# A change to a kernel

A Trainium2 kernel in raw Bass. Each change is traced through the code before it is run; then its result is given, and at the end why.

## The inputs

From the reference program:

~~~python
D_MODEL = 1024
BATCH = 1
SEQ = 512
DEPTH = 1
DEC_BATCH = 8
DEC_SEQ = 1
PAST_LEN = 4096
PAGE_SIZE = 128
MIX_WIDTH = D_MODEL
POOL_WIDTH = MIX_WIDTH // 2
POOL_GROUPS = 4
POOL_GROUP_DIM = POOL_WIDTH // POOL_GROUPS
POOL_WINDOWS = (2, 4, 8, 16)
POOL_BUF = max(POOL_WINDOWS) - 1
MLSTM_WIDTH = MIX_WIDTH - POOL_WIDTH
MLSTM_HEADS = 4
MLSTM_HEAD_DIM = MLSTM_WIDTH // MLSTM_HEADS
MLSTM_CHUNK = 64
N_MEM = 256
CA_HEADS = 4
CA_HEAD_DIM = D_MODEL // CA_HEADS
N_GROUPS = 4
EXPERTS_PER_GROUP = 4
N_EXPERTS = N_GROUPS * EXPERTS_PER_GROUP
TOP_K = 2
D_EXPERT = D_MODEL // 4
ALPHA = (2 * DEPTH) ** 0.25
BETA = (8 * DEPTH) ** -0.25
LN_EPS = 1e-5
GATE_OFF = POOL_WIDTH + 4 * MLSTM_WIDTH
IN_COLS = GATE_OFF + 2 * MLSTM_HEADS
kernel_name = "hymba_pool_mlstm_memxattn_hmoe_step"
F32 = jnp.float32
~~~

The reference program's inputs, by name, type and shape:

~~~text
x_prompt: float32 [1, 512, 1024]
x_sample: float32 [8, 1, 1024]
mem_prompt: float32 [1, 256, 1024]
cache_pool: float32 [1, 8, 15, 512]
state_mlstm_C: float32 [1, 8, 4, 128, 128]
state_mlstm_n: float32 [1, 8, 4, 128]
state_mlstm_m: float32 [1, 8, 4]
cache_mem_k: float32 [1, 8, 256, 4, 256]
cache_mem_v: float32 [1, 8, 256, 4, 256]
emb_ln_g: float32 [1024]
emb_ln_b: float32 [1024]
w_in: float32 [1, 1024, 2568]
b_i: float32 [1, 4]
b_f: float32 [1, 4]
pool_w: float32 [1, 4, 128, 128]
pool_scale: float32 [1, 512]
mlstm_norm_g: float32 [1, 512]
w_out: float32 [1, 1024, 1024]
ln1_g: float32 [1, 1024]
ln1_b: float32 [1, 1024]
ca_wq: float32 [1, 1024, 1024]
ca_wk: float32 [1, 1024, 1024]
ca_wv: float32 [1, 1024, 1024]
ca_wo: float32 [1, 1024, 1024]
ln2_g: float32 [1, 1024]
ln2_b: float32 [1, 1024]
w_gr: float32 [1, 1024, 4]
b_gr: float32 [1, 4]
w_er: float32 [1, 1024, 16]
b_er: float32 [1, 16]
w_gate: float32 [1, 16, 1024, 256]
w_up: float32 [1, 16, 1024, 256]
w_down: float32 [1, 16, 256, 1024]
ln3_g: float32 [1, 1024]
ln3_b: float32 [1, 1024]
~~~

## The kernel

This version passes the check below. Parts that the changes do not touch are left out, as marked.

~~~python
import numpy as np
import concourse.bass as bass
from concourse import mybir
from contextlib import ExitStack
F32 = mybir.dt.float32
BF16 = mybir.dt.bfloat16
U32 = mybir.dt.uint32
I32 = mybir.dt.int32
ALU = mybir.AluOpType
ACT = mybir.ActivationFunctionType
AX = mybir.AxisListType.X
D = 1024
NP_, NS = 512, 8
NTOK = NP_ + NS
TR = 128
NT = 5
SAMPLES = 3
# ... lines 18 to 21 left out
KC = D // 128
# ... lines 23 to 27 left out
NE, NG, EG = 16, 4, 4
DE = 256
C = 128
# ... lines 31 to 54 left out
LW = 3
# ... lines 56 to 59 left out
COLS = 396 + 128
# ... lines 61 to 63 left out
BIG = -3.0e38
NOROW = 4095
def rows_of(t):
    return NS if t == SAMPLES else TR
# ... lines 68 to 84 left out
        for n, lane, count, rank in PASS[p]:
# ... lines 86 to 96 left out
def layer_kernel(nc, a, o):
    (o_xp, o_xs, o_ppool, o_pC, o_pn, o_pm, o_pmk, o_pmv, o_spool, o_sC, o_sn, o_sm) = o
    ctx = ExitStack()
    with ctx:
        def sb(name, shape, dt=F32):
            return ctx.enter_context(nc.sbuf_tensor(name, shape, dt))
        def sem(name):
            return ctx.enter_context(nc.semaphore(name))
# ... lines 105 to 118 left out
        con = sb("con", [128, COLS])
# ... lines 120 to 142 left out
        ps = [ctx.enter_context(nc.psum_tensor(f"ps{i}", [128, 512], F32)) for i in range(8)]
        RING_A, RING_D, MBANK = ps[0:3], ps[3:6], ps[6:8]
        ident = con[:, 0:128]
        invc = con[:, 256:320].rearrange("p (g c) -> p g c", g=4)
        def view(lo, n, pat=None, **kw):
# ... lines 148 to 167 left out
        memn = view(16878, 2048, "p (m d) -> p m d", m=2)
# ... lines 169 to 183 left out
        xturn = view(9376, NT * D, "p (t k q) -> p t k q", t=NT, k=KC)
        xg = view(6304, 3072, "p (s d) -> p s d", s=3)
        picks = view(6304, NT * C, "p (t c) -> p t c", t=NT)
        slots16 = con[:, 396:396 + C]
# ... lines 188 to 213 left out
        rt = smp[0:TR, 0:NT * 100].rearrange("p (t c) -> p t c", t=NT)
        lgT = smp[:, 512:512 + 2 * TR].rearrange("p (b c) -> p b c", b=2)
        Mb16 = sb("Mb16", [TR, NT, NE], BF16)
        dst = sb("dst", [TR, 2, NT], U32)
        tokg = smp[0:TR, 1024:1024 + 2 * LW * NT].rearrange("p (t k w) -> p t k w", t=NT, k=2)
        lists = smp[0:C, 1056:1056 + LW * NE].rearrange("p (e w) -> p e w", w=LW)
        list1 = smp[0:C, 1106:1106 + LW]
        flag = sb("flag", [1, 1], I32)
        turn = smp[0:1, 1001:1005]
        part3 = smp[:, 0:2 * NT].rearrange("p (t q) -> p t q", t=NT)
        mean3, square3 = smp[:, 16:16 + NT], smp[:, 24:24 + NT]
        sortc = smp[:, 2304:2304 + SORTC]
        lists2 = smp[:, 2400:2400 + LW * KCOL].rearrange("p (n w) -> p n w", w=LW)
        idx2 = smp[:, 2446:2446 + KCOL].bitcast(U32)
        chosen = smp[0:1, 2462:2462 + NSORT].bitcast(I32)
        eps = sb("eps", [128, 1])
        act_full, act_free, dve_full, dve_free = sem("act_full"), sem("act_free"), sem("dve_full"), sem("dve_free")
# ... lines 231 to 237 stand in the diff
        x3_centred, x3_scaled, last_ready, x_out, half_out = [sem(s) for s in ("x3_centred", "x3_scaled", "last_ready", "x_out", "half_out")]
        var_ready, rstd_ready = sem("var_ready"), sem("rstd_ready")
        out_done, beta_out = sem("out_done"), sem("beta_out")
        mk_out, mv_out, mask_out = sem("mk_out"), sem("mv_out"), sem("mask_out")
# ... lines 242 to 260 left out
        rt_act, rt_dve = sem("rt_act"), sem("rt_dve")
        mask_ready, dst_ready, lst_zero, lst_out, idx_in = [sem(s) for s in ("mask_ready", "dst_ready", "lst_zero", "lst_out", "idx_in")]
# ... lines 263 to 271 left out
        sortc_in, chosen_ready, idx2_ready, pick_known = [sem(s) for s in ("sortc_in", "chosen_ready", "idx2_ready", "pick_known")]
# ... lines 273 to 276 left out
        x3_in = [sem(f"x3_in{t}") for t in range(NT)]
# ... lines 278 to 314 left out
        def _(pe):
            na, nd = [0], [0]
            def bank_a():
                k = na[0]
                na[0] += 1
                if k >= 3:
                    pe.wait_ge(act_free, k - 2)
                return RING_A[k % 3]
            def bank_d():
                k = nd[0]
                nd[0] += 1
                if k >= 3:
                    pe.wait_ge(dve_free, k - 2)
                return RING_D[k % 3]
            mm = nc.tensor.matmul
# ... lines 330 to 333 left out
            def contract(out, lhs, rhs, n=KC):
                for k in range(n):
                    last = mm(out, lhs(k), rhs(k), start=(k == 0), stop=(k == n - 1))
                return last
            def project(name, cts, src=xT, groups=GRP):
                w = use_block(name)
                for ct in cts:
                    for c0, cn in groups:
                        bk = bank_a()
                        last = contract(bk[:, 0:cn], lambda k: w[:, k, ct * 128:ct * 128 + 128],
# ... lines 344 to 361 stand in the diff
                        else:
                            use_block(name)
                    last = mm(bk[:, :], memT[:, k, m * 128:m * 128 + 128], w[:, k, :], start=(k == 0), stop=(k == KC - 1))
                last.then_inc(act_full, 1)
                used[BI[name]] = (act_full, na[0])
                at["memory", name, m] = na[0]
            def transpose_cache():
                pe.wait_ge(cache_in, 16)
                bk = bank_d()
                n = NS * NPOOL
                for g in range(4):
                    last = nc.tensor.transpose(bk[:, g * n:g * n + n], cache[:, g * 128:g * 128 + 128], ident[0:n, 0:n])
                last.then_inc(dve_full, 1)
            def transpose_keys(m):
                pe.wait_ge(act_free, at["memory", "wk1", m])
                for q in range(2):
                    bk = bank_a()
                    for k in range(4):
                        last = nc.tensor.transpose(bk[:, k * 128:k * 128 + 128], mkn[:, m, (4 * q + k) * 128:(4 * q + k + 1) * 128], ident)
                    last.then_inc(act_full, 1)
            def transpose_x(t, ready, nth=None):
                pe.wait_ge(ready, t + 1 if nth is None else nth + 1)
                n = rows_of(t)
                for q in range(2):
                    bk = bank_a()
                    for k in range(4):
# ... lines 388 to 397 stand in the diff
            transpose_keys(0)
            memory_block("wv0", 1)
            transpose_keys(1)
            transpose_x(0, x0_ready)
            memory_block("wv1", 0)
            for t in (1, 2, 3):
                transpose_x(t, x0_ready)
            memory_block("wv1", 1)
            transpose_cache()
# ... lines 407 to 412 stand in the diff
                    for g in range(4):
                        k = 2 * g + j
                        last = mm(bk[32 * g:32 * g + 32, 0:cn], wg[:, 8 * k:8 * k + 32], xT[:, k, c0:c0 + cn], start=(j == 0), stop=(j == 1))
                last.then_inc(act_full, 1)
            gate_parts = na[0]
            project("q", range(1))
            pe.wait_ge(act_free, gate_parts)
            for c0, cn in GRP:
                bk = bank_a()
                mm(bk[0:36, 0:cn], con[:, 340:376], parts[:, c0:c0 + cn], start=True, stop=True).then_inc(act_full, 1)
            project("q", range(1, 4))
            project("k", range(4))
            qk_groups = na[0]
            w = use_block("v")
            for t in range(NQT):
                bk = bank_d()
                contract(bk[:, :], lambda k: xT[:, k, t * TR:t * TR + TR], lambda k: w[:, k, :]).then_inc(dve_full, 1)
            bk = bank_d()
# ... lines 431 to 443 left out
            nc.tensor.transpose(bk[0:NS, 44:48], frow[:, NP_:NTOK], ident[0:4, 0:4]).then_inc(dve_full, 1)
# ... lines 445 to 459 left out
            def scores(h):
                for t in range(NQT):
                    bk = bank_d()
                    mm(bk[:, 0:NP_ - t * TR], kT[:, h, t * TR:t * TR + TR], qT[:, h, t * TR:NP_], start=True, stop=True).then_inc(dve_full, 1)
# ... lines 464 to 528 left out
            for i, g in enumerate((2, 3, 1, 0)):
                pe.wait_ge(dif_done, i + 1)
                for c0, cn in GRP:
                    bk = bank_a()
                    mm(bk[:, 0:cn], poolw[:, g, :], uT[:, g, PADC + c0:PADC + c0 + cn], start=True, stop=True).then_inc(act_full, 1)
# ... lines 534 to 556 left out
            banks = []
            for name in WO:
                banks.append(bank_d())
                w = use_block(name)
                for k in (4, 5, 6, 2, 3, 1, 0):
                    if k == 2:
                        pe.wait_ge(act_free, na[0])
# ... lines 564 to 567 left out
            for name, bk in zip(WO, banks):
                w = wring[:, BI[name] % WR]
                mm(bk[0:TR, :], mixT[:, KC - 1, 0:TR], w[:, KC - 1, :], start=False, stop=True).then_inc(dve_full, 1)
# ... lines 571 to 591 left out
            pe.wait_ge(act_free, at["x2 rows", 2])
# ... lines 593 to 596 left out
            pe.wait_ge(act_free, na[0])
            project("wq0", range(4), groups=GRP[1:2])
            project("wq1", range(4), groups=GRP[1:2])
            pe.wait_ge(act_free, na[0])
# ... lines 601 to 607 left out
            pe.wait_ge(act_free, na[0])
# ... lines 609 to 669 left out
            def transpose_context():
                pe.wait_ge(ctx_copied, 1)
                bk = bank_a()
                for ec in range(2):
                    last = nc.tensor.transpose(bk[:, ec * 256:ec * 256 + 128], ctxs[:, ec * 128:ec * 128 + 128], ident)
                last.then_inc(act_full, 1)
                at["sample context"] = na[0]
            def router(t):
                n = rows_of(t)
                bk = bank_a()
                for j in range(2):
                    for g in range(4):
                        k = 2 * g + j
                        last = mm(bk[32 * g:32 * g + 32, 0:n], wr[:, 20 * k:20 * k + 32], xT[:, k, START[t]:START[t] + n], start=(j == 0), stop=(j == 1))
                last.then_inc(act_full, 1)
                at["router", t] = na[0]
            def router_rows(t, bk=None):
                n = rows_of(t)
                pe.wait_ge(act_free, at["router", t])
                bk = bk or bank_d()
                mm(bk[0:n, 0:20], lgT[:, t % 2, 0:n], con[:, 376:396], start=True, stop=True).then_inc(dve_full, 1)
                at.setdefault(("router rows", t), nd[0])
# ... lines 692 to 699 stand in the diff
                                  start=(i == 0), stop=(i == min(t, NT - 1)))
# ... lines 701 to 714 stand in the diff
                    mm(bank[:, 0:336], ident, con[:, 0:336], start=True, stop=True)
            pe.wait_ge(act_free, contexts_early)
            WC = ("wc0", "wc1")
            rows_project(0, WC, ctxT)
            transpose_sample_scores()
            rows_project(1, WC[0:1], ctxT)
            transpose_sample_probs()
            transpose_x(0, x2_ready)
            rows_project(1, WC[1:2], ctxT, lambda: sample_context((0, 1, 2)))
            pe.wait_ge(act_free, at["x2 rows", 0])
# ... lines 725 to 728 left out
            transpose_x(1, x2_ready)
            sample_context((3, 4, 5))
            pe.wait_ge(act_free, at["x2 rows", 1])
            router(1)
            logits_bank = bank_d()
            at["router rows", 1] = nd[0]
# ... lines 735 to 738 left out
            count_choices(0)
            transpose_context()
            def samples_between():
                pe.wait_ge(act_free, at["sample context"])
                rows_samples(WC, ctxT)
            rows_project(4, WC[0:1], ctxT, samples_between)
# ... lines 745 to 771 stand in the diff
            def turn_rows(p):
                if p > 1:
                    pe.wait_ge(xgT_act, p)
                    pe.wait_ge(xgT_dve, p - 1)
                pe.wait_ge(xg_in[p % 3], 16 * -(-p // 3))
                for q in range(2):
                    for j in range(4):
                        kk = 4 * q + j
                        last = nc.tensor.transpose(ps[q][:, j * C:j * C + C], xg[:, p % 3, kk * 128:kk * 128 + 128], ident)
                    last.then_inc(xgT_full, 1)
            def columns(p):
                if len(PASS[p]) == 1:
                    return [(PASS[p][0][0] % WS, 0, C)]
# ... lines 785 to 849 left out
            for i, t in enumerate(LAST_NORM[1:]):
                pe.wait_ge(x3_in[t], 16)
                for q in range(2):
                    for c in range(2):
                        last = mm(ps[2 * i + q][:, :], ident, y_rows[:, t, c, q * 512:q * 512 + 512], start=(c == 0), stop=(c == 1))
                    last.then_inc(sum_full, 1)
        @block.sync
        def _(sp):
# ... lines 858 to 867 left out
                sp.dma_start(kvr[:, n % 3], kv_src[n].rearrange("(m p) h e -> p m (h e)", p=128)).then_inc(kv_in[n % 3], 16)
            def gate_up_load(e, n):
                s = n % WS
                sp.dma_start(gu[s][:, 0], one_expert(gate_w, e)).then_inc(gu_in[s], 16)
# ... lines 872 to 881 stand in the diff
                sp.dma_start(xn[:, t, :], xp[START[t]:START[t] + TR, :]).then_inc(x_in, 16)
            sp.dma_start(xn[0:NS, SAMPLES, :], a["x_sample"][:, 0, :]).then_inc(x_in, 16)
            sp.dma_start(gb[:, 0, :], a["emb_ln_g"].partition_broadcast(128)).then_inc(emb_in, 16)
            sp.dma_start(gb[:, 1, :], a["emb_ln_b"].partition_broadcast(128)).then_inc(emb_in, 16)
            block_load(2)
            sp.dma_start(cache, a["cache_pool"][0].rearrange("b r c -> (b r) c")).then_inc(cache_in, 16)
# ... lines 888 to 937 left out
            with sp.If(over > 0):
                sp.wait_ge(gu_full, NPASS)
                sp.wait_ge(lst_out, 16 * 2 * NT)
# ... lines 941 to 943 left out
                with sp.Fori(0, NE) as e:
# ... lines 945 to 948 left out
                    for c in range(NCH):
# ... lines 950 to 953 left out
                        sp.dma_start(list1.bitcast(U32).unsqueeze(1), lst_e[c * C:c * C + C, bass.ds(e, 1), :]).then_inc(ov_idx, 16)
                sp.wait_ge(ov_go, NE * NCH + 1)
# ... lines 956 to 960 left out
            sp.dma_start(o_xs.rearrange("b one d -> (b one) d"), y_rows[0:NS, SAMPLES, 0, :]).then_inc(x_out, 16)
# ... lines 962 to 977 left out
        def _(act):
            nf = [0]
            steps = [0]
            A = nc.scalar.activation
            def full():
                k = nf[0]
                nf[0] += 1
                act.wait_ge(act_full, k + 1)
                return RING_A[k % 3]
            def link(ins):
# ... lines 988 to 997 stand in the diff
                A(dstn[:, m, hf * 512:hf * 512 + 512], bk[:, :], ACT.Copy).then_inc(act_free, 1)
                act.wait_ge(act_free, nf[0])
                out = (o_pmk if name == "k" else o_pmv)[0, 0].rearrange("(m p) h e -> p m (h e)", p=128)
                act.dma_start(out[:, m, hf * 512:hf * 512 + 512], dstn[:, m, hf * 512:hf * 512 + 512]).then_inc(mk_out if name == "k" else mv_out, 16)
            def take_keys(m):
                for q in range(2):
                    bk = full()
                    A(mkT[:, 4 * q:4 * q + 4, m * 128:m * 128 + 128], bk[:, :].rearrange("p (k c) -> p k c", k=4), ACT.Copy).then_inc(act_free, 1)
            def take_x(t):
                n = rows_of(t)
                for q in range(2):
                    bk = full()
# ... lines 1010 to 1033 left out
            act.wait_ge(small_in, 16 * 13)
# ... lines 1035 to 1038 left out
            act.wait_ge(act_free, nf[0])
# ... lines 1040 to 1044 left out
            A(trow[:, 0:NP_], trow[:, 0:NP_], ACT.Exp, scale=-1.0).then_inc(rows_act, 1)
# ... lines 1046 to 1064 left out
            def take_og(cts):
                for ct in cts:
                    for c0, cn in GRP:
                        bk = full()
                        A(sgT[:, ct, c0:c0 + cn], bk[:, 0:cn], ACT.Exp, scale=-1.0).then_inc(act_free, 1)
            def finish_og(cts):
                act.wait_ge(act_free, nf[0])
                x = sgT[:, cts[0]:cts[1] + 1, :]
                link(A(x, x, ACT.Ln, bias=1.0))
                A(x, x, ACT.Exp, scale=-1.0).then_inc(sig_done, 1)
# ... lines 1075 to 1077 left out
            A(sg8[:, 20:24], sg8[:, 8:12], ACT.Exp, scale=-1.0).then_inc(sgate_exp, 1)
# ... lines 1079 to 1128 left out
            for n in range(NQ):
                bk = full()
                act.wait_ge(nmax_done, n + 1)
                A(Er[:, n % 4, :], bk[:, 0:NM], ACT.Exp, bias=mx4[:, n % 4:n % 4 + 1], accum_out=mx4[:, 4 + n % 4:5 + n % 4]).then_inc(act_free, 1)
# ... lines 1133 to 1141 left out
            A(Es, RING_D[(at["sample scores"] - 1) % 3][0:32, 0:NM], ACT.Exp, bias=mx4[0:32, 0:1], accum_out=mx4[0:32, 4:5]).then_inc(s_exp, 1)
            def take_router(t):
                n = rows_of(t)
                bk = full()
                if t >= 2:
                    act.wait_ge(dve_full, at["router rows", t - 2])
                A(lgT[:, t % 2, 0:n], bk[:, 0:n], ACT.Identity, bias=colv[:, 10:11]).then_inc(act_free, 1)
            def route_exp(n):
                r = rt[0:rows_of(n), n, :]
                act.wait_ge(rt_dve, 2 * n + 1)
                A(r[:, 20:24], r[:, 20:24], ACT.Exp, accum_out=r[:, 92:93]).then_inc(rt_act, 1)
                act.wait_ge(rt_dve, 2 * n + 2)
                A(r[:, 93:94], r[:, 93:94], ACT.Exp).then_inc(rt_act, 1)
# ... lines 1155 to 1161 left out
            def turn_x(t):
                n = rows_of(t)
                act.wait_ge(x2_ready, t + 1)
                A(xturn[0:n, t], xn[0:n, t, :].rearrange("p (q k) -> p k q", k=KC), ACT.Copy).then_inc(x2_turned, 1)
                act.wait_ge(x2_turned, t + 1)
                act.dma_start(x2_d[START[t]:START[t] + n, :], xturn[0:n, t].rearrange("p k q -> p (k q)")).then_inc(x2_out, 16)
# ... lines 1168 to 1174 left out
            route_exp(0)
# ... lines 1176 to 1178 left out
            route_exp(1)
            take_sample_context()
            take_sample_rows(cross_rows)
            at["cross rows"] = nf[0]
# ... lines 1183 to 1185 left out
            take_x(SAMPLES)
            route_exp(2)
            take_router(SAMPLES)
            turn_x(SAMPLES)
# ... lines 1190 to 1197 stand in the diff
                A(xgT[:, p % 3, 0:4, :], ps[0][:, :].rearrange("p (k c) -> p k c", k=4), ACT.Copy).then_inc(xgT_act, 1)
            def expert_exp(p):
                act.wait_ge(gu_full, p + 1)
                if p > 0:
                    act.wait_ge(hh_ready, p)
                A(sgm, GU[p % 2][:, 0:DE], ACT.Exp, scale=-1.0).then_inc(sgm_ready, 1)
            def expert_hidden(p):
                act.wait_ge(hT_full, p + 1)
                A(hT[:, p % 2], HT[p % 2][:, 0:2 * C].rearrange("p (f c) -> p f c", f=2), ACT.Copy).then_inc(hT_ready, 1)
            def expert_out(p):
# ... lines 1208 to 1211 left out
                A(ysb[:, p % 3, 0:512], ps[4][:, :], ACT.Copy, scale=entry(p)[:, 1:2]).then_inc(y_act, 1)
            act.wait_ge(x2_out, 16 * NT)
            for q in range(2):
                act.wait_ge(xgT_full, q + 1)
                last = A(xgT[:, 0, 4 * q:4 * q + 4, :], ps[6 + q][:, :].rearrange("p (k c) -> p k c", k=4), ACT.Copy)
# ... lines 1217 to 1233 left out
            with act.If(over > 0):
                act.wait_ge(y_full, NPASS)
                with act.Fori(0, NE * NCH) as n:
                    act.wait_ge(ov_pe, n * 4 + MULTIPLIED)
                    A(sgm, GU[0][:, 0:DE], ACT.Exp, scale=-1.0).then_inc(ov_sg, 1)
# ... lines 1239 to 1244 left out
            for i, t in enumerate(LAST_NORM):
# ... lines 1246 to 1248 left out
                A(squares[0:n, :], xn[0:n, t, :], ACT.Square, bias=mean3[0:n, t:t + 1], accum_out=square3[0:n, t:t + 1]).then_inc(x3_square, 1)
# ... lines 1250 to 1259 left out
        def _(dve):
            V = nc.vector
            nf = [0]
            steps = [0]
            def full():
                k = nf[0]
                nf[0] += 1
                dve.wait_ge(dve_full, k + 1)
                return RING_D[k % 3]
            def link(ins):
                steps[0] += 1
                ins.then_inc(dve_step, 1)
                dve.wait_ge(dve_step, steps[0])
# ... lines 1273 to 1297 left out
            dve.wait_ge(x_in, 80)
# ... lines 1299 to 1307 left out
            dve.wait_ge(con_in, 16)
# ... lines 1309 to 1335 left out
            dve.wait_ge(dve_free, nf[0])
# ... lines 1337 to 1340 left out
            V.tensor_tensor(sg8[:, 16:20], sg8[:, 24:28], sg8[:, 8:12], ALU.subtract).then_inc(sgate_dif, 1)
# ... lines 1342 to 1356 left out
            dve.wait_ge(dve_free, nf[0])
# ... lines 1358 to 1416 left out
            def pool_diff(g):
# ... lines 1418 to 1430 left out
                V.scalar_tensor_tensor(us, csum[:, g, :], 1.0 / w, us, ALU.mult, ALU.subtract).then_inc(dif_done, 1)
# ... lines 1432 to 1463 left out
            def take_logits(t):
                bk = full()
                n = rows_of(t)
                V.tensor_copy(rt[0:n, t, 0:20], bk[0:n, 0:20]).then_inc(dve_free, 1)
            def residual(t, signal, between=(), meanwhile=None):
                for q in range(2):
                    if q == 1:
                        for step in between:
                            step()
                    bk = full()
                    x = xn[:, t, q * 512:q * 512 + 512]
                    V.scalar_tensor_tensor(x, x, ALPHA, bk[:, :], ALU.mult, ALU.add).then_inc(dve_free, 1)
                    dve.wait_ge(dve_free, nf[0])
                    if q == 0:
                        statistics(t, 0)
                norm(t, signal, first_known=True, meanwhile=meanwhile)
            def residual_samples(rows, signal):
                dve.wait_ge(act_free, at[rows])
                x = xn[0:NS, SAMPLES, :]
                link(V.scalar_tensor_tensor(x, x, ALPHA, mixed_rows if rows == "mixed rows" else cross_rows, ALU.mult, ALU.add))
                norm(SAMPLES, signal)
            dve.wait_ge(gb_in, 32)
# ... lines 1486 to 1492 left out
            dve.wait_ge(dve_free, nf[0])
# ... lines 1494 to 1514 left out
            def finish_probs(n):
                dve.wait_ge(act_free, at["attend", n])
                s = n % 4
                V.reciprocal(mx4[:, 8 + s:9 + s], mx4[:, 4 + s:5 + s]).then_inc(inv_done, 1)
            def sample_scores(b):
                dve.wait_ge(kq_done, b + 1)
                V.tensor_reduce(sS[:, :, 4 * b:4 * b + 4], kvr[:, b % 3].rearrange("p m (h e) -> p m h e", h=4), AX, ALU.add).then_inc(k_used, 1)
# ... lines 1522 to 1532 left out
            for n in range(NQ):
                k = at["attend", n] - 1
                dve.wait_ge(act_full, k + 1)
                V.tensor_reduce(mx4[:, n % 4:n % 4 + 1], RING_A[k % 3][:, 0:NM], AX, ALU.max, negate=True).then_inc(nmax_done, 1)
# ... lines 1537 to 1547 left out
            def sample_softmax():
                bk = full()
                assert nf[0] == at["sample scores"]
                V.tensor_reduce(mx4[0:32, 0:1], bk[0:32, 0:NM], AX, ALU.max, negate=True).then_inc(s_nmax, 1)
                dve.wait_ge(s_exp, 1)
                V.reciprocal(mx4[0:32, 8:9], mx4[0:32, 4:5]).then_inc(dve_free, 1)
                dve.wait_ge(dve_free, nf[0])
# ... lines 1555 to 1562 left out
            def routing(n):
                rows = rows_of(n)
# ... lines 1565 to 1567 left out
            def choose(n):
                rows, r, one = routing(n)
                gmax, m1, m2, acc, first = one["gmax"], one["m1"], one["m2"], one["acc"], one["first"]
                g, e16, gx, og, o1, o2, ein = [r[:, lo:hi] for lo, hi in ((0, 4), (4, 20), (20, 24), (24, 28), (28, 32), (32, 36), (36, 40))]
                O1, O2, tmp = [r[:, lo:lo + 16].rearrange("p (g j) -> p g j", g=NG) for lo in (40, 56, 72)]
                group = og.unsqueeze(2).broadcast_to([rows, NG, EG])
                by_expert = lambda x: x.unsqueeze(1).broadcast_to([rows, NG, EG])
                rank = con[0:rows, 336:340]
                link(V.tensor_reduce(gmax, g, AX, ALU.max))
                V.tensor_scalar(gx, g, gmax, None, ALU.subtract).then_inc(rt_dve, 1)
# ... lines 1578 to 1585 left out
                link(V.scalar_tensor_tensor(ein, o1, BIG, ein, ALU.mult, ALU.add))
                link(V.tensor_reduce(m2, ein, AX, ALU.max))
                V.tensor_scalar(one["xx"], m2, m1, None, ALU.subtract).then_inc(rt_dve, 1)
                link(V.scalar_tensor_tensor(o2, ein, m2, rank, ALU.is_equal, ALU.mult))
                link(V.tensor_reduce(first, o2, AX, ALU.max))
                link(V.tensor_scalar(o2, o2, first, None, ALU.is_equal))
                V.scalar_tensor_tensor(O1, group, acc, by_expert(o1), ALU.is_equal, ALU.mult)
                link(V.scalar_tensor_tensor(O2, group, acc, by_expert(o2), ALU.is_equal, ALU.mult))
                V.tensor_tensor(Mb16[0:rows, n, :], r[:, 40:56], r[:, 56:72], ALU.add).then_inc(mask_ready, 1)
            def gates(n):
                rows, r, one = routing(n)
                pg, xx = one["pg"], one["xx"]
                g1, g2 = [tokg[0:rows, n, k, 1:2] for k in range(2)]
                dve.wait_ge(rt_act, 2 * n + 2)
                link(V.scalar_tensor_tensor(pg, xx, 1.0, pg, ALU.add, ALU.mult))
                link(V.reciprocal(g1, pg))
                link(V.tensor_tensor(g2, g1, xx, ALU.mult))
            total = sort[:, 0:NE]
            def list_rows(n):
                rows, r, one = routing(n)
# ... lines 1606 to 1618 stand in the diff
                V.tensor_copy(dst[0:rows, :, n], r[:, 89:91]).then_inc(dst_ready, 1)
            dve.wait_ge(gb_in, 64)
            def choose_now(n):
                dve.wait_ge(dve_free, nf[0])
                choose(n)
            def list_now(n):
                gates(n)
                list_rows(n)
            residual(0, x2_ready)
            sample_softmax()
# ... lines 1629 to 1643 stand in the diff
                ncol = KCOL + NSORT
                hit = sort[:, 304:304 + NE * ncol].rearrange("p (c e) -> p c e", e=NE)
                names = sort[:, 752:752 + NE * ncol].rearrange("p (c e) -> p c e", e=NE)
                kcol, row0 = sortc[:, 0:ncol], sortc[:, ncol:ncol + KCOL]
                room, mask = sortc[:, ncol + KCOL:ncol + KCOL + NSORT], sortc[:, ncol + KCOL + NSORT:SORTC]
                expert = con[:, 320:336]
                by_rank = lambda x: x.unsqueeze(1).broadcast_to([128, NE, NE])
                by_column = lambda x, n: x.unsqueeze(1).broadcast_to([128, n, NE])
                picked, many = sort[:, 1200:1200 + ncol], sort[:, 1232:1232 + NE]
                link(V.scalar_tensor_tensor(key, total, float(NE), expert, ALU.mult, ALU.add))
                link(V.tensor_tensor(key, key, mask, ALU.mult))
                link(V.tensor_tensor(above, by_rank(key), key.unsqueeze(2).broadcast_to([128, NE, NE]), ALU.is_gt))
                link(V.tensor_reduce(rank, above, AX, ALU.add))
                link(V.tensor_tensor(hit, by_column(rank, ncol), kcol.unsqueeze(2).broadcast_to([128, ncol, NE]), ALU.is_equal))
                link(V.tensor_tensor(names[:, :, :], hit, by_column(expert, ncol), ALU.mult))
                link(V.tensor_reduce(picked, names, AX, ALU.add))
# ... lines 1660 to 1667 left out
                V.tensor_copy(flag[0:1, 0:1], rank[0:1, 0:1]).then_inc(flag_ready, 1)
            sort_experts()
            GU = ps[2:4]
            def expert_in(p):
                dve.wait_ge(xgT_full, 2 * p + 2)
                V.tensor_copy(xgT[:, p % 3, 4:8, :], ps[1][:, :].rearrange("p (k c) -> p k c", k=4)).then_inc(xgT_dve, 1)
            def expert_hidden(p):
# ... lines 1675 to 1679 left out
                V.reciprocal(sgm, sgm).then_inc(hsteps, 1)
# ... lines 1681 to 1684 left out
            def expert_out(p):
# ... lines 1686 to 1689 left out
                V.tensor_scalar(ysb[:, p % 3, 512:D], ps[5][:, :], entry(p)[:, 1:2], None, ALU.mult).then_inc(y_dve, 1)
# ... lines 1691 to 1698 left out
            with dve.If(over > 0):
                for i in range(3):
                    dve.wait_ge(y_out[i], 16 * (NPASS // 3))
                with dve.Fori(0, NE * NCH) as n:
                    dve.wait_ge(ov_pe, n * 4 + TURNED)
                    V.tensor_copy(xgT[:, 0, 0:4, :], ps[0][:, :].rearrange("p (k c) -> p k c", k=4)).then_inc(ovs, 1)
                    V.tensor_copy(xgT[:, 0, 4:8, :], ps[1][:, :].rearrange("p (k c) -> p k c", k=4)).then_inc(ov_dve, 1)
# ... lines 1706 to 1708 left out
                    V.reciprocal(sgm, sgm).then_inc(ovs, 1)
# ... lines 1710 to 1714 left out
                    V.tensor_copy(hT[:, 0], ps[6][:, 0:2 * C].rearrange("p (f c) -> p f c", f=2)).then_inc(ov_dve, 1)
                    dve.wait_ge(ov_pe, n * 4 + DONE)
                    V.tensor_scalar(ysb[:, 0, 0:512], ps[4][:, :], list1[:, 1:2], None, ALU.mult).then_inc(ovs, 1)
                    V.tensor_scalar(ysb[:, 0, 512:D], ps[5][:, :], list1[:, 1:2], None, ALU.mult).then_inc(ov_dve, 1)
                    dve.wait_ge(ov_out, n * 16 + 16)
            dve.wait_ge(gb_in, 96)
            dve.wait_ge(xa_ready, NT)
            for i, t in enumerate(LAST_NORM):
# ... lines 1723 to 1728 left out
                for q in range(2):
                    lo, hi = q * 512, q * 512 + 512
# ... lines 1731 to 1735 left out
                    V.tensor_tensor_reduce(out=x[:, lo:hi], in0=x[:, lo:hi], in1=total_q, scale=1.0, scalar=0.0,
                                           op0=ALU.add, op1=ALU.add, accum_out=part3[0:n, t, q:q + 1]).then_inc(row_parts, 1)
# ... lines 1738 to 1742 left out
                V.reciprocal(r, r).then_inc(x3_rstd, 1)
                if i in (0, NT - 1):
                    dve.wait_ge(x3_centred, i + 1)
                    dve.wait_ge(x3_rstd, i + 1)
                    for lo, hi in ((0, D),) if i == 0 else ((0, 512), (512, D)):
                        V.scalar_tensor_tensor(centred[:, lo:hi], centred[:, lo:hi], r, gb[0:n, 1, lo:hi], ALU.mult, ALU.add).then_inc(last_ready, 1)
        @block.gpsimd
        def _(pool):
            G = nc.gpsimd
            steps = [0]
            def link(ins):
                steps[0] += 1
                ins.then_inc(pool_step, 1)
                pool.wait_ge(pool_step, steps[0])
# ... lines 1757 to 1762 left out
            col = lambda ap: ap.rearrange("(c one) -> c one", one=1)
            pool.dma_start(colv[0:4, 8:9], col(a["b_i"][0])).then_inc(small_in, 16)
            pool.dma_start(colv[32:36, 9:10], col(a["b_f"][0])).then_inc(small_in, 16)
            pool.dma_start(colv[0:4, 10:11], col(a["b_gr"][0])).then_inc(small_in, 16)
            pool.dma_start(colv[4:20, 10:11], col(a["b_er"][0])).then_inc(small_in, 16)
            for g in range(4):
                pool.dma_start(colv[:, g:g + 1], col(a["pool_scale"][0, g * 128:g * 128 + 128])).then_inc(small_in, 16)
                pool.dma_start(colv[:, 4 + g:5 + g], col(a["mlstm_norm_g"][0, g * 128:g * 128 + 128])).then_inc(small_in, 16)
# ... lines 1771 to 1787 left out
            pool.dma_start(poolw[:, :, :], a["pool_w"][0].rearrange("g c e -> c g e")).then_inc(small_in, 16)
# ... lines 1789 to 1794 left out
            for w in (0, 2):
                G.iota(tokz[:, :, :, w].bitcast(I32), pattern=[[0, R // 128], [0, NE]], base=NOROW, channel_multiplier=0).then_inc(memset_done, 1)
# ... lines 1797 to 1871 left out
            def norm_vectors(gname, bname):
                pool.dma_start(gb[:, 0, :], a[gname][0].partition_broadcast(128)).then_inc(gb_in, 16)
                pool.dma_start(gb[:, 1, :], a[bname][0].partition_broadcast(128)).then_inc(gb_in, 16)
# ... lines 1875 to 1888 left out
            pool.wait_ge(x1_ready, NT)
# ... lines 1890 to 1893 left out
            pool.dma_start(sortc, a["consts"][:, SORT0:SORT0 + SORTC]).then_inc(sortc_in, 16)
            pool.dma_start(sq2_d, qs2).then_inc(sq2_out, 16)
            for b in range(NS):
# ... lines 1897 to 1899 left out
                G.tensor_tensor(x, x, qb[:, b % 4:b % 4 + 1].broadcast_to([128, 2, D]), ALU.mult).then_inc(kq_done, 1)
# ... lines 1901 to 1903 left out
            for w, second in ((0, 0), (2, NTOK)):
                G.iota(tokg[:, 0:SAMPLES, :, w].bitcast(I32), pattern=[[TR, SAMPLES], [second, 2]], base=0, channel_multiplier=1).then_inc(tok_ready, 1)
                for t in (SAMPLES, 4):
                    G.iota(tokg[:, t, :, w].bitcast(I32), pattern=[[second, 2]], base=START[t], channel_multiplier=1).then_inc(tok_ready, 1)
            pool.wait_ge(tok_ready, 6)
            def scatter_lists(n):
                pool.wait_ge(dst_ready, n + 1)
                m = rows_of(n)
                for k in range(2):
                    pool.indirect_dma_start(out=lst_d, out_offset=bass.IndirectOffsetOnAxis(ap=dst[0:m, k, n:n + 1], axis=0),
                                            in_=tokg[0:m, n, k, :].bitcast(U32), in_offset=None).then_inc(lst_out, 16)
            for t in range(3):
                norm_rstd(t)
            scatter_lists(0)
            norm_rstd(SAMPLES)
            scatter_lists(1)
            norm_rstd(4)
            for n in range(2, NT):
                scatter_lists(n)
            pool.wait_ge(lst_out, 16 * 2 * NT)
            pool.dma_start(lists.bitcast(U32), lst_e[0:C, :, :]).then_inc(idx_in, 16)
            def list_load(p):
                i = p - NFULL
                pool.indirect_dma_start(out=lists2[:, i, :].bitcast(U32), out_offset=None, in_=lst_d,
                                        in_offset=bass.IndirectOffsetOnAxis(ap=idx2[:, i:i + 1], axis=0)).then_inc(lists_in[p % 3], 16)
# ... lines 1929 to 1940 left out
            pool.wait_ge(x2_out, 16 * NT)
# ... lines 1942 to 1995 left out
~~~

## The check

Each version is built for the chip and then run in the instruction-level simulator with its race detector on. The run must end, and the outputs must be finite and agree with the reference within bounds. A version can fail by a data race, a semaphore race, a deadlock, NaN or inf, wrong values, a read of memory that it has not written, or a refusal by the build. The simulator fills memory that was never written with NaN and refuses most reads of bytes that still belong to an earlier tile.

## Change 1, to the kernel above

~~~diff
--- before.py
+++ after.py
@@ -231,7 +231,7 @@
         dve_step, act_step, pool_step = sem("dve_step"), sem("act_step"), sem("pool_step")
         mem_in = [sem(f"mem_in{m}") for m in range(2)]
         wk_in = [sem(f"wk_in{q}") for q in range(3)]
-        con_in, x_in, gb_in, small_in, cache_in = [sem(s) for s in ("con_in", "x_in", "gb_in", "small_in", "cache_in")]
+        ident_in, con_in, x_in, gb_in, small_in, cache_in = [sem(s) for s in ("ident_in", "con_in", "x_in", "gb_in", "small_in", "cache_in")]
         wgr_in, st_in, emb_in = sem("wgr_in"), sem("st_in"), sem("emb_in")
         blk_in = [sem(f"blk_in{i}") for i in range(WR)]
         x0_ready, x1_ready, x2_ready, rows_out = sem("x0_ready"), sem("x1_ready"), sem("x2_ready"), sem("rows_out")
@@ -344,18 +344,19 @@
                                         lambda k: src[:, k, c0:c0 + cn])
                         last.then_inc(act_full, 1)
                 used[BI[name]] = (act_full, na[0])
-            pe.wait_ge(con_in, 16)
-            for m in range(2):
+            pe.wait_ge(ident_in, 16)
+            def turn_memory(m, banks):
                 pe.wait_ge(mem_in[m], 16)
                 for q in range(2):
-                    bk = bank_a() if q == 0 else bank_d()
                     for k in range(4):
-                        last = nc.tensor.transpose(bk[:, k * 128:k * 128 + 128], memn[:, m, (4 * q + k) * 128:(4 * q + k + 1) * 128], ident)
+                        last = nc.tensor.transpose(banks[q][:, k * 128:k * 128 + 128], memn[:, m, (4 * q + k) * 128:(4 * q + k + 1) * 128], ident)
                     last.then_inc(act_full if q == 0 else dve_full, 1)
-            def memory_block(name, m):
+            def memory_block(name, m, between=None):
                 w = wring[:, 0] if name == "wk0" else use_block(name)
                 bk = bank_a()
                 for k in range(KC):
+                    if k == 5 and between:
+                        between()
                     if name == "wk0" and m == 0 and k % 2 == 0:
                         if k < 6:
                             pe.wait_ge(wk_in[k // 2], 16)
@@ -388,10 +389,14 @@
                         last = nc.tensor.transpose(bk[:, k * n:k * n + n], xn[0:n, t, (4 * q + k) * 128:(4 * q + k + 1) * 128], ident[0:n, 0:n])
                     last.then_inc(act_full, 1)
                 at["x2 rows", t] = na[0]
-            for m in range(2):
-                pe.wait_ge(act_free, m + 1)
-                pe.wait_ge(dve_free, m + 1)
-                memory_block("wk0", m)
+            turn_memory(0, (bank_a(), bank_d()))
+            second = (bank_a(), bank_d())
+            pe.wait_ge(act_free, 1)
+            pe.wait_ge(dve_free, 1)
+            memory_block("wk0", 0, lambda: turn_memory(1, second))
+            pe.wait_ge(act_free, 2)
+            pe.wait_ge(dve_free, 2)
+            memory_block("wk0", 1)
             for m in range(2):
                 memory_block("wk1", m)
             memory_block("wv0", 0)
@@ -407,6 +412,7 @@
             transpose_x(4, x0_ready)
             pe.wait_ge(act_free, na[0])
             pe.wait_ge(wgr_in, 48)
+            pe.wait_ge(con_in, 16)
             for c0, cn in GRP:
                 bk = bank_a()
                 for j in range(2):
@@ -692,8 +698,8 @@
             def count_choices(n):
                 pe.wait_ge(mask_ready, n + 1)
                 bk = bank_d()
-                for t in range(n, n + (2 if n == NT - 1 else 1)):
-                    m = rows_of(min(t, NT - 1))
+                for t in range(n, NT + 1 if n == SAMPLES else n + 1):
+                    m = TR
                     for i in range(min(t + 1, NT)):
                         ni = rows_of(i)
                         last = mm(bk[0:m, t * NE:t * NE + NE], (trib if i == t else onesb)[0:ni, 0:m], Mb16[0:ni, i, :],
@@ -701,14 +707,14 @@
                 last.then_inc(dve_full, 1)
             def pick_rows(t):
                 n = rows_of(t)
-                pe.wait_ge(dst_ready, t + 1)
+                pe.wait_ge(pick_known, {0: 1, 1: 2, 2: 3, 4: 4, SAMPLES: 5}[t])
                 pe.wait_ge(x2_turned, t + 1)
                 for q in range(2):
                     if t == 0:
                         mm(ps[6 + q][:, :], ident, con[:, 128:129].broadcast_to([128, 512]), start=True, stop=False)
                     for j in range(4):
-                        last = mm(ps[6 + q][:, j * C:j * C + C], xturn[0:n, t, 4 * q + j, :], picks[0:n, t, :], start=False, stop=(t == NT - 1 and j == 3))
-                    if t == NT - 1:
+                        last = mm(ps[6 + q][:, j * C:j * C + C], xturn[0:n, t, 4 * q + j, :], picks[0:n, t, :], start=False, stop=(t == SAMPLES and j == 3))
+                    if t == SAMPLES:
                         last.then_inc(xgT_full, 1)
             def keep_running(bank, n):
                 for _ in range(n):
@@ -745,27 +751,30 @@
             transpose_x(2, x2_ready)
             pe.wait_ge(act_free, at["x2 rows", 2])
             router(2)
-            count_choices(1)
             router_rows(2)
             rows_project(4, WC[1:2], ctxT, lambda: transpose_x(SAMPLES, x2_ready))
             for name in WC:
                 used[BI[name]] = (dve_full, nd[0])
             pe.wait_ge(act_free, na[0])
             router(SAMPLES)
+            count_choices(1)
+            pick_rows(0)
             router_rows(SAMPLES)
             count_choices(2)
-            pick_rows(0)
-            pick_rows(1)
+            keep_running(ps[5], 2)
             transpose_x(4, x2_ready)
+            keep_running(ps[5], 2)
             pe.wait_ge(act_free, na[0])
             router(4)
+            keep_running(ps[5], 1)
             router_rows(4)
+            pick_rows(1)
             pick_rows(2)
-            count_choices(3)
-            keep_running(RING_A[na[0] % 3], 5)
-            count_choices(4)
-            pick_rows(3)
+            keep_running(ps[5], 4)
+            count_choices(SAMPLES)
+            keep_running(RING_A[na[0] % 3], 3)
             pick_rows(4)
+            pick_rows(SAMPLES)
             pe.wait_ge(dve_free, nd[0])
             pe.wait_ge(act_free, na[0])
             GU, YB, HT = ps[2:4], ps[4:6], ps[6:8]
@@ -872,10 +881,12 @@
                 sp.dma_start(gu[s][:, 1], one_expert(up_w, e)).then_inc(gu_in[s], 16)
             def down_load(e, n):
                 sp.dma_start(dn[n % WS], one_expert(down_w, e)).then_inc(dn_in[n % WS], 16)
-            for m in range(2):
+            def memory_load(m):
                 sp.dma_start(memn[:, m, :], a["mem_prompt"][0, m * 128:m * 128 + 128, :]).then_inc(mem_in[m], 16)
+            memory_load(0)
             for q in range(4):
                 sp.dma_start(wring[:, 0, 2 * q:2 * q + 2, :], BLOCKS[0][1][:, 2 * q:2 * q + 2, :]).then_inc(wk_in[q] if q < 3 else blk_in[0], 16)
+            memory_load(1)
             block_load(1)
             xp = a["x_prompt"][0]
             for t in PROMPT:
@@ -988,10 +999,11 @@
                 steps[0] += 1
                 ins.then_inc(act_step, 1)
                 act.wait_ge(act_step, steps[0])
-            act.dma_start(con[:, :], a["consts"][:, 0:COLS]).then_inc(con_in, 16)
+            act.dma_start(ident, a["consts"][:, 0:128]).then_inc(ident_in, 16)
             for m in range(2):
                 bk = full()
                 A(memT[:, 0:4, m * 128:m * 128 + 128], bk[:, :].rearrange("p (k c) -> p k c", k=4), ACT.Copy).then_inc(act_free, 1)
+            act.dma_start(con[:, 128:COLS], a["consts"][:, 128:COLS]).then_inc(con_in, 16)
             def take_memory(name, hf, m):
                 dstn = mkn if name == "k" else mv
                 bk = full()
@@ -1190,8 +1202,12 @@
             take_x(4)
             take_router(4)
             turn_x(4)
-            route_exp(3)
-            route_exp(4)
+            act.wait_ge(rt_dve, 2 * SAMPLES + 1)
+            for t in (SAMPLES, 4):
+                last = A(rt[:, t, 20:24], rt[:, t, 20:24], ACT.Exp, accum_out=rt[:, t, 92:93])
+            last.then_inc(rt_act, 1)
+            act.wait_ge(rt_dve, 2 * SAMPLES + 2)
+            A(rt[:, SAMPLES:NT, 93:94], rt[:, SAMPLES:NT, 93:94], ACT.Exp).then_inc(rt_act, 1)
             GU, HT = ps[2:4], ps[6:8]
             def expert_in(p):
                 act.wait_ge(xgT_full, 2 * p + 1)
@@ -1606,13 +1622,10 @@
                 bk = full()
                 tmp = r[:, 72:88]
                 last = V.scalar_tensor_tensor(tmp, bk[0:rows, n * NE:(n + 1) * NE], float(NE), con[0:rows, 320:336], ALU.mult, ALU.add)
-                if n == NT - 1:
-                    last = V.tensor_copy(total, bk[:, NT * NE:(NT + 1) * NE])
                 last.then_inc(dve_free, 1)
-                V.tensor_tensor(r[:, 95:96], r[:, 40:41], r[:, 56:57], ALU.add).then_inc(pick_known, 1)
+                link(V.tensor_tensor(r[:, 95:96], r[:, 40:41], r[:, 56:57], ALU.add))
                 dve.wait_ge(dve_free, nf[0])
-                dve.wait_ge(pick_known, n + 1)
-                V.tensor_scalar(picks[0:rows, n, :], slots16[0:rows, :], tmp[:, 0:1], r[:, 95:96], ALU.is_equal, ALU.mult)
+                V.tensor_scalar(picks[0:rows, n, :], slots16[0:rows, :], tmp[:, 0:1], r[:, 95:96], ALU.is_equal, ALU.mult).then_inc(pick_known, 1)
                 both = r[:, 40:72].rearrange("p (k e) -> p k e", k=2)
                 link(V.tensor_tensor(both, both, tmp.unsqueeze(1).broadcast_to([rows, 2, NE]), ALU.mult))
                 link(V.tensor_reduce(r[:, 89:91], both, AX, ALU.add))
@@ -1629,15 +1642,70 @@
             residual(1, x2_ready, between=(take_sample_probs,))
             residual(2, x2_ready, between=(lambda: take_logits(0), lambda: choose_now(0), lambda: take_logits(1), lambda: choose_now(1)))
             list_now(0)
-            residual(4, x2_ready, between=(lambda: residual_samples("cross rows", x2_ready), lambda: list_now(1),
-                                           lambda: take_logits(2), lambda: choose_now(2)), meanwhile=lambda: gates(2))
+            V.memset(rt[:, SAMPLES, :], 0.0)
+            residual(4, x2_ready, between=(lambda: residual_samples("cross rows", x2_ready), lambda: take_logits(2), lambda: choose_now(2)),
+                     meanwhile=lambda: gates(1))
             take_logits(SAMPLES)
-            list_rows(2)
-            choose_now(SAMPLES)
+            list_rows(1)
+            list_now(2)
             take_logits(4)
-            choose_now(4)
-            list_now(SAMPLES)
-            list_now(4)
+            dve.wait_ge(dve_free, nf[0])
+            def choose_last():
+                r = rt[:, SAMPLES:NT, :]
+                col = lambda i: r[:, :, i]
+                wide = lambda i: r[:, :, i:i + 1].broadcast_to([TR, 2, EG])
+                gmax, m1, acc, xx, first = 88, 89, 91, 93, 94
+                g, gx, og, o1, o2, ein = [r[:, :, lo:hi] for lo, hi in ((0, 4), (20, 24), (24, 28), (28, 32), (32, 36), (36, 40))]
+                e16, O1, O2, tmp = [r[:, :, lo:lo + 16].rearrange("p t (g j) -> p t g j", g=NG) for lo in (4, 40, 56, 72)]
+                group = og.unsqueeze(3).broadcast_to([TR, 2, NG, EG])
+                by_expert = lambda x: x.unsqueeze(2).broadcast_to([TR, 2, NG, EG])
+                rank = con[:, 336:340].unsqueeze(1).broadcast_to([TR, 2, EG])
+                link(V.tensor_reduce(col(gmax), g, AX, ALU.max))
+                V.tensor_tensor(gx, g, wide(gmax), ALU.subtract).then_inc(rt_dve, 1)
+                dve.wait_ge(rt_dve, 2 * SAMPLES + 1)
+                link(V.scalar_tensor_tensor(og, gx, 0.0, rank, ALU.is_equal, ALU.mult))
+                link(V.tensor_reduce(col(acc), og, AX, ALU.max))
+                link(V.tensor_tensor(og, og, wide(acc), ALU.is_equal))
+                link(V.tensor_tensor(tmp, group, e16, ALU.mult))
+                link(V.tensor_reduce(ein, tmp.rearrange("p t g j -> p t j g"), AX, ALU.add))
+                link(V.tensor_reduce(col(m1), ein, AX, ALU.max))
+                link(V.tensor_tensor(ein, ein, wide(m1), ALU.subtract))
+                link(V.scalar_tensor_tensor(o1, ein, 0.0, rank, ALU.is_equal, ALU.mult))
+                link(V.tensor_reduce(col(first), o1, AX, ALU.max))
+                link(V.tensor_tensor(o1, o1, wide(first), ALU.is_equal))
+                link(V.scalar_tensor_tensor(ein, o1, BIG, ein, ALU.mult, ALU.add))
+                link(V.tensor_reduce(col(acc), ein, AX, ALU.max))
+                V.tensor_copy(col(xx), col(acc)).then_inc(rt_dve, 1)
+                link(V.tensor_tensor(o2, ein, wide(acc), ALU.is_equal))
+                link(V.tensor_tensor(o2, o2, rank, ALU.mult))
+                link(V.tensor_reduce(col(first), o2, AX, ALU.max))
+                link(V.tensor_tensor(o2, o2, wide(first), ALU.is_equal))
+                V.tensor_tensor(O1, group, by_expert(o1), ALU.mult)
+                link(V.tensor_tensor(O2, group, by_expert(o2), ALU.mult))
+                V.tensor_tensor(Mb16[:, SAMPLES:NT, :], r[:, :, 40:56], r[:, :, 56:72], ALU.add).then_inc(mask_ready, 1)
+            def list_last():
+                r = rt[:, SAMPLES:NT, :]
+                pg, xx = r[:, :, 92:93], r[:, :, 93:94]
+                g1, g2 = [tokg[:, SAMPLES:NT, k, 1:2] for k in range(2)]
+                tmp = r[:, :, 72:88]
+                dve.wait_ge(rt_act, 2 * SAMPLES + 2)
+                link(V.scalar_tensor_tensor(pg, xx, 1.0, pg, ALU.add, ALU.mult))
+                link(V.reciprocal(g1, pg))
+                V.tensor_tensor(g2, g1, xx, ALU.mult)
+                link(V.tensor_tensor(r[:, :, 95:96], r[:, :, 40:41], r[:, :, 56:57], ALU.add))
+                bk = full()
+                link(V.scalar_tensor_tensor(tmp, bk[:, SAMPLES * NE:NT * NE].rearrange("p (t e) -> p t e", t=2), float(NE),
+                                            con[:, 320:336].unsqueeze(1).broadcast_to([TR, 2, NE]), ALU.mult, ALU.add))
+                V.tensor_scalar(picks[:, 4, :], slots16, tmp[:, 1, 0:1], r[:, 1, 95:96], ALU.is_equal, ALU.mult).then_inc(pick_known, 1)
+                V.tensor_scalar(picks[0:NS, SAMPLES, :], slots16[0:NS, :], tmp[0:NS, 0, 0:1], r[0:NS, 0, 95:96], ALU.is_equal, ALU.mult).then_inc(pick_known, 1)
+                V.tensor_copy(total, bk[:, NT * NE:(NT + 1) * NE]).then_inc(dve_free, 1)
+                dve.wait_ge(dve_free, nf[0])
+                both = r[:, :, 40:72].rearrange("p t (k e) -> p t k e", k=2)
+                link(V.tensor_tensor(both, both, tmp.unsqueeze(2).broadcast_to([TR, 2, 2, NE]), ALU.mult))
+                link(V.tensor_reduce(r[:, :, 89:91], both, AX, ALU.add))
+                V.tensor_copy(dst[:, :, SAMPLES:NT], r[:, :, 89:91].rearrange("p t k -> p k t")).then_inc(dst_ready, 2)
+            choose_last()
+            list_last()
             def sort_experts():
                 dve.wait_ge(sortc_in, 16)
                 key, above, rank = sort[:, 16:32], sort[:, 32:288].rearrange("p (e f) -> p e f", f=NE), sort[:, 288:304]
~~~

### Trace

1. Hunks in order.
 - New semaphore `ident_in`.
 - PE: `turn_memory`, and `memory_block` with `between`; RING_A and RING_D slots 0 and 1, memT.
 - PE: `con_in` wait moved ahead of the gate matmuls.
 - PE: `count_choices(SAMPLES)` now covers t = 3, 4, 5, all with m = 128.
 - PE: `pick_rows` waits on `pick_known`.
 - PE tail: reordered counts and picks, plus `keep_running(ps[5], …)`.
 - SP: memory half 1 loaded after the wk0 quarters.
 - ACT: con loaded in two DMAs; last two `route_exp` merged.
 - DVE: `list_rows` signals `pick_known` after picks; memset of `rt[:, SAMPLES, :]`; reordered takes; new `choose_last` and `list_last`.

2. Memory head. `turn_memory(0)` takes A0 and D0, `second` takes A1 and D1, and `memory_block("wk0", 0)` takes A2. act_full rises 1 (turn 0), 2 (turn 1, inside the block at k = 5), 3 (block). ACT consumes A0, A1, A2 in that order. The interleaved transposes write other banks than the open accumulation, so `first_mm` clears do not meet. Block 0 waits act_free 1 and dve_free 1, block 1 waits 2 and 2. SP loads half 1 without any wait. This closes for PE and ACT.

3. Split con load. Is `con[:, 128:]` read before it arrives? PE waits `con_in` before `con[:, 340:376]`, and DVE waits it before its later reads. ACT issues the second load after both memT copies, and the second copy needs DVE's first dve_free. If DVE waited for `con_in` before its own memT copies there would be a cycle; those copies lie in left-out lines, so this stays open and carries no verdict.

4. Counters. mask_ready: choose(0), (1), (2) give 3 and `choose_last` gives 4; `count_choices(3)` waits 4. pick_known: 1, 2, 3 from `list_rows`, 4 for t = 4, 5 for SAMPLES, matching the dictionary. rt_dve: 6, then 7 and 8; rt_act: 6, then 7 and 8; waits are 7, 8 and 8. dst_ready: 3 + 2 = 5 meets `n + 1` up to 5. A compute increment of 2 goes beyond the Trainium skill's quick-reference rule of 1; whether the builder objects is not shown.

5. `count_choices(3)` in one bank: groups t = 3, 4, 5 run one after the other on columns 48, 64, 80, so each group's `start` clears bits only after the previous group has finished. This closes.

6. RING_D order. Both sides count slots, so do the sequences agree? PE after WC0 of tile 4: `router_rows(2)`, WC1 of tile 4, `count_choices(1)`, `router_rows(SAMPLES)`, `count_choices(2)`, `router_rows(4)`, `count_choices(SAMPLES)`. DVE: residual(4) q = 0 (WC0), `take_logits(2)`, q = 1 (WC1), `take_logits(SAMPLES)`, `list_rows(1)`, `list_rows(2)`, `take_logits(4)`, `list_last`. The third and fourth slots are swapped: `take_logits(SAMPLES)` takes the bank of `count_choices(1)`, and `list_rows(1)` takes the bank of `router_rows(SAMPLES)`. The waits balance, so nothing hangs. The sample logits become columns 0:20 of a count bank, and the counts of tile 1 become columns 16:32 of a logits bank. That makes routing wrong, and `dst` for tile 1 may point outside the list.

7. `keep_running(ps[5], 2)`. `RING_D = ps[3:6]`, so ps[5] is ring slot 2. It stands right after `count_choices(2)`. Let x be the slot number of `router_rows(SAMPLES)`. The three ring banks then hold x-1 (counts of 1), x (sample logits) and x+1 (counts of 2), so ps[5] is one of them whatever x mod 3 is. Does PE know that DVE has read it? The 0-based `bank_d` for x+1 waits `dve_free >= x-1`, which covers slots up to x-2 only. `mask_ready` 3 comes from `choose(2)`, which runs before residual(4)'s second half, itself x-2. `transpose_x` waits `x2_ready` only afterwards.

8. So the matmul into `bank[:, 0:336]` is ordered against no DVE read of that bank. DVE reads columns 0:20 or 16:48 of all 128 partitions or of 8, all within 0:336. If ps[5] is x+1 the counts are overwritten; if x or x-1, the same for logits or counts 1. The PSUM page adds that TensorE write and VectorE read of one bank and quadrant at once is a collision. Finding: an unordered write against a read on every residue.

9. `choose_last`, gx. Line: `V.tensor_tensor(gx, g, wide(gmax), ALU.subtract).then_inc(rt_dve, 1)` raises rt_dve to 7. DVE then waits 7 and issues `V.scalar_tensor_tensor(og, gx, 0.0, rank, ALU.is_equal, ALU.mult)`, which reads columns 20:24. ACT waits `rt_dve >= 2 * SAMPLES + 1` = 7 and runs `A(rt[:, t, 20:24], rt[:, t, 20:24], ACT.Exp, …)`, writing the same columns in place. Does anything order the read before the write? The next DVE signal to ACT is rt_dve 8, far later, and ACT's exp does not wait for it. The maximum would turn from 0 into exp(0) = 1, so the test against 0.0 could also fail. This is a second race, certain on every schedule. The second exp is safe: it works on column 93 while DVE reads `acc` in column 91.

10. Remaining operands. The memset fills rows 8 to 127 of rt[3], so the 128-row operations there read finite values: pg = 4 · 2 = 8, whose reciprocal is finite. Whether those smp bytes are live for another view is in left-out lines. The 4-D patterns have partition plus three free dimensions, and the `[128, 1]` scalars are of legal form. `pick_rows` writes ps[6] and ps[7], outside both rings.

11. Weighing. Three faults follow from printed lines: the PE write to ps[5] against unread ring data, the ACT write of gx against DVE's read, and the swapped ring order, whose wrong numbers appear when outputs are compared unless an index escapes first. The two races are unordered on every schedule, and the ps[5] write comes early in the router tail. The forecast is a data race, with wrong values as the next likeliest report.

Verdict before the run: it fails with a data race (chance of passing: 2 in 100).

### Result

The version deadlocked.

~~~text
DeadlockException: Deadlock detected!
simulate(): machine quiescent with 11 timeline(s) still parked — deadlock:
  Core 0: DVE waits for PL, PL waits for DVE.
  The program has branches, so an instruction said to be still to come may never run.
  Core 0: DVE is stuck at I-4836 (TensorScalarPtr, kernel.py:1310): rstd_ready (Sem134) is 14 and must be >= 15. PL I-5576 (TensorTensor, kernel.py:1848) would add 1, but comes 5 instructions after I-5568, where PL is stuck.
  Core 0: PL is stuck at I-5568 (RegisterMove, just before kernel.py:1981): dst_ready (Sem191) is 1 and must be >= 2. DVE I-4849 (TensorCopy, kernel.py:1632) would add 1, but comes 8 instructions after I-4836, where DVE is stuck; 2 more instructions would add to it.
  Core 0: SP is stuck at I-2777 (EventSemaphore, just before kernel.py:933): act_full (Sem100) is 159 and must be >= 162. PE I-1723 (Matmult, kernel.py:389) would add 1, but comes 4 instructions after I-1719, where PE is stuck; 2 more instructions would add to it.
  Core 0: ACT is stuck at I-3761 
~~~

## Trying a fix

DVE's norm of tile 4 waits for `rstd_ready` 15 (now 14). Pool would add it in `norm_rstd(4)`, but sits before that in `scatter_lists(1)`, needing `dst_ready` 2 (now 1). DVE gives that in `list_rows(1)`, which the change moved from `residual(4)`'s `between` to after it: a cycle. The ACT line is cut. Pool must run `norm_rstd(4)` first; returning the list work would undo the planned move. The same slip is step 6's ring swap: `list_rows(1)` must precede `take_logits(SAMPLES)`, as on PE. Two faults wait behind: step 7's `ps[5]` is a live ring bank, whereas `RING_A[na[0] % 3]` is released at all four places; step 9's `gx` must be read before ACT is signalled.

~~~diff
--- before.py
+++ after.py
@@ -762,14 +762,14 @@
             router_rows(SAMPLES)
             count_choices(2)
-            keep_running(ps[5], 2)
+            keep_running(RING_A[na[0] % 3], 2)
             transpose_x(4, x2_ready)
-            keep_running(ps[5], 2)
+            keep_running(RING_A[na[0] % 3], 2)
             pe.wait_ge(act_free, na[0])
             router(4)
-            keep_running(ps[5], 1)
+            keep_running(RING_A[na[0] % 3], 1)
             router_rows(4)
             pick_rows(1)
             pick_rows(2)
-            keep_running(ps[5], 4)
+            keep_running(RING_A[na[0] % 3], 4)
             count_choices(SAMPLES)
             keep_running(RING_A[na[0] % 3], 3)
@@ -1646,6 +1646,6 @@
             residual(4, x2_ready, between=(lambda: residual_samples("cross rows", x2_ready), lambda: take_logits(2), lambda: choose_now(2)),
                      meanwhile=lambda: gates(1))
+            list_rows(1)
             take_logits(SAMPLES)
-            list_rows(1)
             list_now(2)
             take_logits(4)
@@ -1662,7 +1662,7 @@
                 rank = con[:, 336:340].unsqueeze(1).broadcast_to([TR, 2, EG])
                 link(V.tensor_reduce(col(gmax), g, AX, ALU.max))
-                V.tensor_tensor(gx, g, wide(gmax), ALU.subtract).then_inc(rt_dve, 1)
+                link(V.tensor_tensor(gx, g, wide(gmax), ALU.subtract))
+                V.scalar_tensor_tensor(og, gx, 0.0, rank, ALU.is_equal, ALU.mult).then_inc(rt_dve, 1)
                 dve.wait_ge(rt_dve, 2 * SAMPLES + 1)
-                link(V.scalar_tensor_tensor(og, gx, 0.0, rank, ALU.is_equal, ALU.mult))
                 link(V.tensor_reduce(col(acc), og, AX, ALU.max))
                 link(V.tensor_tensor(og, og, wide(acc), ALU.is_equal))
@@ -1985,7 +1985,6 @@
             scatter_lists(0)
             norm_rstd(SAMPLES)
-            scatter_lists(1)
             norm_rstd(4)
-            for n in range(2, NT):
+            for n in range(1, NT):
                 scatter_lists(n)
             pool.wait_ge(lst_out, 16 * 2 * NT)
~~~

Pool can now give `rstd_ready` 15 with no wait on `dst_ready` 2, so DVE leaves the norm and reaches `list_rows(1)`. The ring sequences agree, and each filler matmul writes a bank whose `act_free` has been awaited. `rt_dve` still rises by two in `choose_last`, first after the read of `gx`. No count changes. The risk lies in left-out lines: other views of `smp` under the memset, and the earlier use of `ps[6:8]`. A pass is somewhat likelier than not. Chance of passing: 66 in 100.

The patched version passed the check.

The pass confirms that the cycle is gone; the patched version was not run on a chip. The ring swap, the filler banks and the `gx` order were not tested alone. The ring could also be mended on PE, with `count_choices(1)` after `router_rows(SAMPLES)`. The bodies of `norm` and `norm_rstd` are left out; that they wait for and add `rstd_ready` 15 is read from the message and the order of the calls. "a live ring bank" is too wide for the fourth filler: past `pick_known` 3, only tile 4's logits may be unread.

## Why change 1 failed

DVE and Pool each take their stream in order, and a wait holds everything behind it; the code and the message show this rule at work. Before the change, `list_now(1)` sat in `between` of `residual(4, …)`, so Pool's wait in the second scatter was met before tile 4's `norm` needed Pool. The Trainium skill's architecture page gives each engine its own instruction stream and program counter, synchronised only through semaphores, so a chip would hang too (not run).

The trace in hindsight. Step 4 fell short, though its counts are right. It closed `dst_ready` with "3 + 2 = 5 meets `n + 1` up to 5", a total, and never asked what Pool must do between increments. Step 6 then said "The waits balance, so nothing hangs" of one ring alone; for the whole program, "nothing hangs" was false. No step visited the printed Pool lines around `scatter_lists(1)`.

The three faults that the trace named follow from the printed code, but the deadlock came first and none was reported. The patched version has none of them, yet no run showed one by itself. Step 11 ranked all three without walking Pool's queue, so the verdict named a data race where the run reported a deadlock.

To carry over. When a change moves a signalling step later on one engine, or a wait earlier, walk the waiting engine's queue in order and check that nothing behind that wait is needed, directly or through another engine, by the signaller before it signals; matching totals do not show this.
